# A change to a kernel

A Trainium2 kernel in Tile. Each change is traced through the code before it is run; then its result is given, and at the end why.

## The inputs

From the reference program:

~~~python
D_MODEL = 1024
BATCH = 1
SEQ = 256
DEPTH = 2
N_MIXERS = 4
Q_BLOCK = 128
GATHER_CHUNK = 16
MAX_POS_OFFSET = 4096
MLA_HEADS = 8
MLA_NOPE = 128
MLA_ROPE = 64
MLA_V = 128
MLA_Q_RANK = 256
MLA_KV_RANK = 256
ROPE_BASE = 10000.0
MOBA_HEADS = 8
MOBA_HD = 128
MOBA_BLOCK = 256
MOBA_TOPK = 3
NSA_HEADS = 8
NSA_GROUPS = 2
NSA_HD = 128
NSA_CMP_LEN = 32
NSA_CMP_STRIDE = 16
NSA_SEL_BLOCK = 64
NSA_SEL_TOPN = 16
NSA_WINDOW = 512
NSA_FORCE_BONUS = 100.0
SB_HEADS = 8
SB_HD = 128
D_FF = 2816
CONV_W = 3
LN_EPS = 1e-5
RMS_EPS = 1e-6
NEG = -1e30
TINY = 1e-30
DEEPNORM_ALPHA = (2 * DEPTH) ** 0.25
DEEPNORM_BETA = (8 * DEPTH) ** -0.25
kernel_name = 'hybrid_mla_moba_nsa_stickbreaking_trunk'
~~~

The reference program's inputs, by name, type and shape:

~~~text
x: float32 [1, 256, 1024]
c: float32 [1, 1024]
positions: int32 [1, 256]
mod_w: float32 [2, 1024, 6144]
mod_b: float32 [2, 6144]
ln_g: float32 [2, 2, 1024]
ln_b: float32 [2, 2, 1024]
ffn_w_in: float32 [2, 1024, 5632]
ffn_conv_w: float32 [2, 3, 2816]
ffn_conv_b: float32 [2, 2816]
ffn_w_out: float32 [2, 2816, 1024]
mla_w_in: float32 [1, 1024, 576]
mla_q_norm: float32 [1, 256]
mla_w_uq: float32 [1, 256, 1536]
mla_kv_norm: float32 [1, 256]
mla_w_ukv: float32 [1, 256, 2048]
mla_w_o: float32 [1, 1024, 1024]
moba_w_in: float32 [1, 1024, 3072]
moba_w_o: float32 [1, 1024, 1024]
nsa_w_in: float32 [0, 1024, 2584]
nsa_cmp_pos: float32 [0, 2, 32, 128]
nsa_cmp_w1: float32 [0, 2, 4096, 128]
nsa_cmp_w2: float32 [0, 2, 128, 128]
nsa_w_o: float32 [0, 1024, 1024]
sb_w_in: float32 [0, 1024, 3072]
sb_w_o: float32 [0, 1024, 1024]
~~~

## The kernel

This version passes the check below. Parts that the changes do not touch are left out, as marked.

~~~python
import math
from collections import deque
from contextlib import ExitStack
import concourse.bass as bass
import concourse.tile as tile
from concourse import mybir
from concourse.masks import make_identity
from concourse._compat import with_exitstack
F32 = mybir.dt.float32
F32R = mybir.dt.float32r
BF16 = mybir.dt.bfloat16
I32 = mybir.dt.int32
AF = mybir.ActivationFunctionType
ALU = mybir.AluOpType
PSUM = bass.MemoryType.PSUM
P = 128
D = 1024
S = 256
NJ = D // P
H = 8
DFF = 2816
NF = DFF // P
ALPHA = math.sqrt(2.0)
LN_EPS = 1e-5
RMS_EPS = 1e-6
ROPE_BASE = 10000.0
MASKED = -1e30
FAR = 1e38
MLA_SCALE = 192.0 ** -0.5
MOBA_SCALE = 128.0 ** -0.5
SLOPES = [2.0 ** -(h + 1) for h in range(H)]
INV_2PI = 1.0 / (2.0 * math.pi)
MAGIC = 12582912.0
# ... lines 34 to 36 left out
PI_SAFE = 3.1415925
OFF_MODB = 0
OFF_LNG = 96
OFF_LNB = 128
OFF_CW = 160
OFF_CB = OFF_CW + 2 * 3 * NF
OFF_QN = OFF_CB + 2 * NF
OFF_KN = OFF_QN + 2
NPAR = OFF_KN + 2
class InOrder:
    def __init__(self, tc, engine):
        self.tc, self.engine, self.last = tc, engine, None
    def __getattr__(self, name):
        f = getattr(self.engine, name)
        def call(*args, **kw):
            b = f(*args, **kw)
            if self.last is not None:
                self.tc.add_manual_dep(
                    b.ins, self.last.name,
                    mybir.DependencyInfo(mybir.DependencyClass.NoSync, mybir.DependencyReason.DATA),
                    reason="issue order")
            self.last = b.ins
            return b
        return call
@with_exitstack
def trunk_kernel(ctx: ExitStack, tc: tile.TileContext, xT, c_col, pos_row, pos_col, par, cst, mod,
                 w_mla_in, w_uqn, w_uqr, w_uk, w_uv, w_mla_o, w_qk, w_v, w_moba_o, w_f1, w_f2, out):
    nc = tc.nc
    V, A, T, Q = (InOrder(tc, e) for e in (nc.vector, nc.scalar, nc.tensor, nc.sync))
    G = nc.gpsimd
    RAWS = 4
    PIECES = 7
    HALF = 1024
    FINE = 512
    one = ctx.enter_context(tc.tile_pool(name="one", bufs=1))
    raws = ctx.enter_context(tc.tile_pool(name="raws", bufs=RAWS))
    wts = ctx.enter_context(tc.tile_pool(name="wts", bufs=PIECES))
    act = ctx.enter_context(tc.tile_pool(name="act", bufs=2))
    tmp = ctx.enter_context(tc.tile_pool(name="tmp", bufs=2))
    psy = ctx.enter_context(tc.tile_pool(name="psy", bufs=5, space=PSUM))
    psm = ctx.enter_context(tc.tile_pool(name="psm", bufs=3, space=PSUM))
    def table(func, ready):
        d = tmp.tile([P, 1], F32, name="tab", tag="tab")
        A.activation(d[0:1], ready[0:1, 0:1], func)
    modc2 = one.tile([P, 2, 6, 2, NJ], F32, name="modc2")
    modc = one.tile([P, 2, 6, NJ], F32, name="modc")
    cb = one.tile([P, NJ, P], F32, name="cb")
    cbf = cb.rearrange("p j n -> p (j n)")
    units = []
    for li in range(2):
        for a, b in ((1, 0), (2, 2), (4, 3), (5, 5)):
            if a == b:
                units += [(li, a, 2 * k, a, 2 * k + 1) for k in range(4)]
            else:
                units += [(li, a, j, b, j) for j in range(NJ)]
    def mod_quarter(u, raw, n):
        li, p0, j0, p1, j1 = units[u]
        k, b = n // 2, n % 2
        pp, jj = ((p0, j0), (p1, j1))[k]
        junk = tmp.tile([P, 512], BF16, name="junk", tag="junk")
        hs = slice(b * 512, (b + 1) * 512)
        V.scalar_tensor_tensor(junk, raw[:, k * D + b * 512:k * D + (b + 1) * 512], 1.0, cbf[:, hs],
                               op0=ALU.mult, op1=ALU.mult, accum_out=modc2[:, li, pp, b, jj:jj + 1])
        if n < 3:
            return
        if (li, p0) == (0, 1):
            for pp in (p0, p1):
                V.tensor_add(modc[:, li, pp, j0:j0 + 1], modc2[:, li, pp, 0, j0:j0 + 1],
                             modc2[:, li, pp, 1, j0:j0 + 1])
        elif j1 == NJ - 1:
            for pp in sorted({p0, p1}):
                V.tensor_add(modc[:, li, pp], modc2[:, li, pp, 0], modc2[:, li, pp, 1])
    class Load:
        def __init__(self, src, unit=None):
            self.src, self.unit, self.raw, self.wh, self.wl = src, unit, None, [None, None], [None, None]
    loads = []
    issued = [0]
    vq, aq = deque(), deque()
    def plan_weight(src):
        ld = Load(src)
        loads.append(ld)
        i = len(loads) - 1
        for p in range(2):
            aq.append((i, p))
            for b in range(HALF // FINE):
                vq.append((i, p, b))
        return ld
    next_unit = [0]
    def plan_mod(n=1):
        for _ in range(n):
            u = next_unit[0]
            next_unit[0] += 1
            loads.append(Load(mod[u], u))
            for k in range(4):
                vq.append((len(loads) - 1, 0, k))
    def issue(upto):
        while issued[0] < len(loads) and issued[0] <= upto:
            ld = loads[issued[0]]
            ld.raw = raws.tile([P, 2 * HALF], F32, name="raw", tag="raw")
            Q.dma_start(ld.raw, ld.src)
            issued[0] += 1
    AHEAD = 2
    def ahead():
        done = set(aq)
        return len({x[:2] for x in vq if loads[x[0]].unit is None and x[:2] not in done})
    def split_hi(n=1):
        for _ in range(n):
            if not aq or ahead() >= AHEAD:
                return
            i, p = aq.popleft()
            issue(i + RAWS - 1)
            ld = loads[i]
            ld.wh[p] = wts.tile([P, HALF], F32R, name="wh", tag="wh")
            ld.wl[p] = wts.tile([P, HALF], F32R, name="wl", tag="wl")
            A.copy(ld.wh[p], ld.raw[:, p * HALF:(p + 1) * HALF])
    def fill(n=1):
        for _ in range(n):
            if not vq:
                return
            i, p, b = vq.popleft()
            ld = loads[i]
            if ld.unit is not None:
                issue(i + RAWS - 1)
                mod_quarter(ld.unit, ld.raw, b)
                continue
            if aq and aq[0] == (i, p):
                split_hi()
            if b == 0:
                split_hi()
            o = b * FINE
            V.tensor_sub(ld.wl[p][:, o:o + FINE], ld.raw[:, p * HALF + o:p * HALF + o + FINE],
                         ld.wh[p][:, o:o + FINE].bitcast(F32))
    def todo(ld, p=1):
        i = loads.index(ld)
        last = 3 if ld.unit is not None else HALF // FINE - 1
        return sum(1 for x in vq if x <= (i, 0 if ld.unit is not None else p, last))
    def need(ld, p=1):
        fill(todo(ld, p))
    def mm3(ps, wh, wl, xh, xl, start, stop):
        T.matmul(ps, wh, xh, start=start, stop=False)
        T.matmul(ps, wl, xh, start=False, stop=False)
        T.matmul(ps, wh, xl, start=False, stop=stop)
    cc = one.tile([P, NJ], F32, name="cc")
    Q.dma_start(cc, c_col)
    plan_mod(1)
    issue(0)
    par_sb = one.tile([P, NPAR], F32, name="par_sb")
    Q.dma_start(par_sb, par)
    def modb(li, pp, j0=0, j1=NJ):
        o = OFF_MODB + (li * 6 + pp) * NJ
        return par_sb[:, o + j0:o + j1]
    def lng(li, k):
        o = OFF_LNG + (li * 2 + k) * NJ
        return par_sb[:, o:o + NJ]
    def lnb(li, k):
        o = OFF_LNB + (li * 2 + k) * NJ
        return par_sb[:, o:o + NJ]
    r = one.tile([P, NJ, S], F32, name="r")
    z = one.tile([P, NJ, S], F32, name="z")
# ... lines 196 to 198 left out
    def load_in(k):
        iraw[k] = raws.tile([P, 2, 576], F32, name="iraw", tag="raw")
        Q.dma_start(iraw[k], w_mla_in[k])
    load_in(0)
    posi = tmp.tile([P, S], I32, name="posi", tag="t")
    posci = one.tile([P, 2], I32, name="posci")
    cst_sb = one.tile([P, 2], F32, name="cst_sb")
    ident = one.tile([P, P], F32, name="ident")
    make_identity(nc, ident)
    eps_ln = one.tile([P, 1], F32, name="eps_ln")
    G.memset(eps_ln, LN_EPS)
    eps_rms = one.tile([P, 1], F32, name="eps_rms")
    G.memset(eps_rms, RMS_EPS)
    meanw = one.tile([P, P], F32, name="meanw")
    G.memset(meanw, 1.0 / D)
    meanr = one.tile([P, P], F32, name="meanr")
    G.memset(meanr, 1.0 / 256)
    swap = one.tile([P, P], F32, name="swap")
# ... lines 217 to 220 left out
    mask = one.tile([P, 384], F32, name="mask")
# ... lines 222 to 225 left out
    ce = one.tile([P, NJ], F32, name="ce")
    A.activation(ce, cc, AF.Exp, scale=-1.0)
    V.tensor_scalar(ce, ce, 1.0, None, op0=ALU.add)
    V.reciprocal(ce, ce)
    V.tensor_mul(ce, ce, cc)
    for hf in range(2):
        ps = psm.tile([P, 4, P], F32, name="cps", tag="mm")
# ... lines 233 to 235 left out
    hin = act.tile([P, NJ, S], F32, name="hin", tag="hh")
    cqp = psy.tile([P, 2, S], F32, name="cqp", tag="y")
    ckp = psy.tile([P, 2, S], F32, name="ckp", tag="y")
    krp = psy.tile([P, S], F32, name="krp", tag="y")
    gb0 = one.tile([P, 2, NJ], F32, name="gb0")
    mb1 = one.tile([P, NJ], F32, name="mb1")
    sin_t = one.tile([P, S], F32, name="sin_t")
    cos_t = one.tile([P, S], F32, name="cos_t")
    posb = one.tile([P, S], F32, name="posb")
    posc = one.tile([P, 2], F32, name="posc")
    def rotary():
        ang = tmp.tile([P, S], F32, name="ang", tag="g")
        V.tensor_copy(posb, posi)
        V.tensor_copy(posc, posci)
        V.tensor_scalar(ang, posb, cst_sb[:, 0:1], None, op0=ALU.mult)
        for dst, turn, quarter in ((sin_t, 0.0, 0.0), (cos_t, 0.25, math.pi / 2)):
            n = tmp.tile([P, S], F32, name="n", tag="t")
            V.tensor_scalar(n, ang, INV_2PI, turn, op0=ALU.mult, op1=ALU.add)
            V.tensor_scalar(n, n, MAGIC, None, op0=ALU.add)
            V.tensor_scalar(n, n, MAGIC, None, op0=ALU.subtract)
            V.scalar_tensor_tensor(dst, n, -PI2_A, ang, op0=ALU.mult, op1=ALU.add)
            V.scalar_tensor_tensor(dst, n, -PI2_B, dst, op0=ALU.mult, op1=ALU.add)
            V.scalar_tensor_tensor(dst, n, -PI2_C, dst, op0=ALU.mult, op1=ALU.add)
            if quarter:
                V.tensor_scalar(dst, dst, quarter, None, op0=ALU.add)
            V.tensor_scalar(dst, dst, PI_SAFE, -PI_SAFE, op0=ALU.min, op1=ALU.max)
            A.activation(dst, dst, AF.Sin)
        V.tensor_scalar(sin_t, sin_t, cst_sb[:, 1:2], None, op0=ALU.mult)
        table(AF.Abs_reciprocal_sqrt, sin_t)
    wuqr = act.tile([P, 2, 512], F32, name="wuqr", tag="k", bufs=1)
    wuqn = act.tile([P, 2, D], F32, name="wuqn", tag="v", bufs=1)
    lat = act.tile([P, 4, S], F32, name="lat", tag="hl")
    wuk = act.tile([P, 2, D], F32, name="wuk", tag="hh")
    wuv = act.tile([P, 2, D], F32, name="wuv", tag="hl")
    for j in range(NJ):
        if j + 1 < NJ:
            plan_mod(1)
            issue(j + 1)
        if j == 0:
            Q.dma_start(posi, pos_row.to_broadcast([P, S]))
            Q.dma_start(cst_sb, cst)
            Q.dma_start(posci, pos_col)
        if j == 1:
            Q.dma_start(z[:, 4:8], xT[:, 4:8])
        if j % 2 == 0 and j < NJ - 2:
            load_in(j // 2 + 1)
        if j == NJ - 2:
            Q.dma_start(wuqr, w_uqr)
            Q.dma_start(wuqn, w_uqn)
        k = j % 2
        raw = iraw[j // 2]
        if k == 0:
            krw = tmp.tile([P, 2, 2, 64], F32, name="krw", tag="krw", bufs=1)
            G.tensor_copy(krw, raw[:, :, 512:576].unsqueeze(2).to_broadcast([P, 2, 2, 64]))
        fill(4)
        if j == 0:
            V.tensor_scalar(mb1, modb(0, 1), 1.0, None, op0=ALU.add)
        V.tensor_add(gb0[:, 0, j:j + 1], modc[:, 0, 1, j:j + 1], mb1[:, j:j + 1])
        V.tensor_add(gb0[:, 1, j:j + 1], modc[:, 0, 0, j:j + 1], modb(0, 0, j, j + 1))
        A.activation(hin[:, j], z[:, j], AF.Identity, scale=gb0[:, 0, j:j + 1], bias=gb0[:, 1, j:j + 1])
        A.mul(r[:, j], z[:, j], ALPHA)
        for i in range(5):
            ps = cqp[:, i] if i < 2 else (ckp[:, i - 2] if i < 4 else krp)
            w = raw[:, k, i * P:(i + 1) * P] if i < 4 else krw[:, k].rearrange("p a b -> p (a b)")
            T.matmul(ps, w, hin[:, j], start=(j == 0 and i in (0, 2, 4)), stop=(j == NJ - 1 and i in (1, 3, 4)))
        if j == 2:
            rotary()
    def rsqrt(dst, v, eps, then=None, between=None):
        n = dst.shape[1]
        tg = "y" if n > 2 else "ys"
        y = tmp.tile([P, n], F32, name="y", tag=tg)
        y2 = tmp.tile([P, n], F32, name="y2", tag=tg)
        A.activation(y, v, AF.Abs_reciprocal_sqrt, bias=eps, scale=1.0)
        if then is not None:
            table(then, y)
        if between is not None:
            between()
        V.tensor_mul(y2, y, y)
        V.scalar_tensor_tensor(y2, v, eps, y2, op0=ALU.add, op1=ALU.mult)
        V.tensor_scalar(y2, y2, -0.5, 1.5, op0=ALU.mult, op1=ALU.add)
        V.tensor_mul(dst, y, y2)
    CUTS = ((0, P), (P, 384))
    class Head:
        def __init__(self, h, qk, v, oh, ol):
            self.h, self.qk, self.v, self.oh, self.ol = h, qk, v, oh, ol
        def scores(self):
            self.ps = ps = psy.tile([P, 384], F32, name="sps", tag="y")
            for i, (q, k) in enumerate(self.qk):
                T.matmul(ps[:, 0:P], q[:, 0:P], k[:, 0:P], start=(i == 0), stop=False)
                T.matmul(ps[:, P:384], q[:, P:S], k, start=False, stop=(i == len(self.qk) - 1))
        def softmax(self, bias, scale=None):
            ps = self.ps
            self.p = s = zf[:, (self.h % 5) * 384:(self.h % 5 + 1) * 384]
            st = tmp.tile([P, 8], F32, name="st", tag="st", bufs=4)
            for i, (a, b) in enumerate(CUTS):
                V.tensor_tensor_reduce(s[:, a:b], ps[:, a:b], bias[:, a:b],
                                       1.0 if scale is None else scale[:, i:i + 1], -3e38,
                                       op0=ALU.add, op1=ALU.max, accum_out=st[:, i:i + 1])
            V.tensor_scalar(st[:, 2:4], st[:, 0:2], -1.0, None, op0=ALU.mult)
            for i, (a, b) in enumerate(CUTS):
                A.activation(s[:, a:b], s[:, a:b], AF.Exp, bias=st[:, 2 + i:3 + i], scale=1.0,
                             accum_out=st[:, 4 + i:5 + i])
            self.st = st
        def normalise(self):
            st, s = self.st, self.p
            V.reciprocal(st[:, 6:8], st[:, 4:6])
            for i, (a, b) in enumerate(CUTS):
                V.tensor_scalar(s[:, a:b], s[:, a:b], st[:, 6 + i:7 + i], None, op0=ALU.mult)
        def turn(self):
            tp = psy.tile([P, 384], F32, name="tps", tag="y")
            for i in range(3):
                T.transpose(tp[:, i * P:(i + 1) * P], self.p[:, i * P:(i + 1) * P], ident)
            self.pT = tmp.tile([P, 384], F32, name="pT", tag="pT", bufs=2)
            A.copy(self.pT, tp)
        def weigh(self):
            v, pT, h = self.v, self.pT, self.h
            self.po = po = psy.tile([P, S], F32, name="po", tag="y")
            T.matmul(po, v[:, 0], pT[:, 0:S], start=True, stop=False)
            T.matmul(po[:, P:S], v[:, 1], pT[:, S:384], start=False, stop=True)
            A.copy(self.oh[:, h], po)
        def rest(self):
            V.tensor_sub(self.ol[:, self.h], self.po, self.oh[:, self.h].bitcast(F32))
    class Norm:
        def __init__(self, li, k):
            self.li, self.k = li, k
        def begin(self):
            self.gate = one.tile([P, NJ], F32, name="gate", tag="gate", bufs=2)
            pp = 2 if self.k == 0 else 5
            V.tensor_add(self.gate, modc[:, self.li, pp], modb(self.li, pp))
            self.acc = tmp.tile([P, 2, S], F32, name="acc", tag="acc", bufs=1)
        def chunks(self, js, pss, between=None):
            acc, sqs = self.acc, {}
            for j, ps in zip(js, pss):
                V.scalar_tensor_tensor(z[:, j], ps, self.gate[:, j:j + 1], r[:, j], op0=ALU.mult, op1=ALU.add)
                if j:
                    sqs[j] = tmp.tile([P, S], F32, name="sq", tag="sq")
                A.activation(sqs[j] if j else acc[:, 1], z[:, j], AF.Square)
            if between is not None:
                between()
            for j in js:
                if 0 < j < NJ - 1:
                    V.tensor_add(acc[:, 0], z[:, 0] if j == 1 else acc[:, 0], z[:, j])
            for j in js:
                if 0 < j < NJ - 1:
                    V.tensor_add(acc[:, 1], acc[:, 1], sqs[j])
                if j == NJ - 2:
                    self.st = psm.tile([P, 2, S], F32, name="stp", tag="mm")
                if j == NJ - 1:
                    T.matmul(self.st[:, 0], meanw, acc[:, 0], start=True, stop=False)
                    T.matmul(self.st[:, 1], meanw, acc[:, 1], start=False, stop=False)
                    T.matmul(self.st[:, 0], meanw, z[:, j], start=False, stop=False)
                    T.matmul(self.st[:, 1], meanw, sqs[j], start=False, stop=True)
        def columns(self):
            li, k = self.li, self.k
            s_, t_, l2 = (4, 3, li) if k == 0 else (1, 0, li + 1)
            self.cols = cols = one.tile([P, 4, NJ], F32, name="cols", tag="cols", bufs=2)
            V.tensor_add(cols[:, 0], modc[:, l2, s_], modb(l2, s_))
            V.tensor_scalar(cols[:, 0], cols[:, 0], 1.0, None, op0=ALU.add)
            V.tensor_mul(cols[:, 1], cols[:, 0], lnb(li, k))
            V.tensor_add(cols[:, 1], cols[:, 1], modc[:, l2, t_])
            V.tensor_add(cols[:, 1], cols[:, 1], modb(l2, t_))
            V.tensor_mul(cols[:, 0], cols[:, 0], lng(li, k))
            V.tensor_scalar(cols[:, 2], lng(li, k), ALPHA, None, op0=ALU.mult)
            V.tensor_scalar(cols[:, 3], lnb(li, k), ALPHA, None, op0=ALU.mult)
        def centre(self, js):
            for j in js:
                V.tensor_sub(z[:, j], z[:, j], self.st[:, 0])
        def scale(self, then):
            m2 = tmp.tile([P, S], F32, name="m2", tag="m2", bufs=1)
            self.rstd = tmp.tile([P, S], F32, name="rstd", tag="rstd", bufs=1)
            A.activation(m2, self.st[:, 0], AF.Square)
            self.centre((0, 1))
            V.scalar_tensor_tensor(m2, m2, -1.0, self.st[:, 1], op0=ALU.mult, op1=ALU.add)
            rsqrt(self.rstd, m2, eps_ln, then, lambda: self.centre((2,)))
        def next_input(self):
            cols = self.cols
            nh = act.tile([P, NJ, S], F32R, name="nh", tag="hh")
            nl = act.tile([P, NJ, S], F32R, name="nl", tag="hl")
# ... lines 414 to 416 left out
            for j in range(NJ):
                V.tensor_mul(z[:, j], z[:, j], self.rstd)
                A.activation(nh[:, j], z[:, j], AF.Identity, bias=cols[:, 1, j:j + 1], scale=cols[:, 0, j:j + 1])
                t = tmp.tile([P, S], F32, name="t", tag="t")
# ... lines 421 to 426 left out
        def residual(self, j):
            A.activation(r[:, j], z[:, j], AF.Identity, bias=self.cols[:, 3, j:j + 1], scale=self.cols[:, 2, j:j + 1])
# ... lines 429 to 444 left out
    class OutProj:
        def __init__(self, tiles, oh, ol, norm):
            self.tiles, self.oh, self.ol, self.norm, self.ps = tiles, oh, ol, norm, {}
        def piece(self, i, p):
            ld = self.tiles[i]
            need(ld, p)
            if i not in self.ps:
                if i < 3:
                    ps = psy.tile([P, 2, S], F32, name="wops", tag="y")
                    self.ps[i] = [ps[:, 0], ps[:, 1]]
                else:
                    self.ps[i] = [psy.tile([P, S], F32, name="wops", tag="y") for _ in range(2)]
            wh = ld.wh[p].rearrange("p (h n) -> p h n", h=4)
            wl = ld.wl[p].rearrange("p (h n) -> p h n", h=4)
            for c in range(2):
                cs = slice(c * P, (c + 1) * P)
                for h in range(4):
                    mm3(self.ps[i][c], wh[:, h, cs], wl[:, h, cs], self.oh[:, 4 * p + h], self.ol[:, 4 * p + h],
                        start=(p == 0 and h == 0 and (c == 0 or i == 3)),
                        stop=(p == 1 and h == 3 and (c == 1 or i == 3)))
        def sums(self, i, between=None):
            if i < 3:
                self.norm.chunks((2 * i, 2 * i + 1), self.ps[i], between)
            else:
                self.norm.chunks((6,), self.ps[i][:1])
                self.norm.chunks((7,), self.ps[i][1:])
    class Ffn:
        LAG = 3
        TAIL = 4
        def __init__(self, li, mods):
            self.li = li
            self.w1, self.w2 = {}, {}
            for f in range(NF):
                self.w1[f] = plan_weight(w_f1[li, f])
                if f >= self.LAG and (f - self.LAG) % 2 == 0:
                    self.w2[(f - self.LAG) // 2] = plan_weight(w_f2[li, (f - self.LAG) // 2])
                plan_mod(mods.get(f, 0))
            self.w2[NF // 2 - 1] = plan_weight(w_f2[li, NF // 2 - 1])
        def target(self, f):
            g = f - self.LAG
            if g >= 0 and g % 2 == 0:
                return self.w2[g // 2], 0
            if g >= 0 and f % 2 == 0 and f - 1 >= self.LAG and False:
                return self.w2[g // 2], 1
            return self.w1[f], 1
        def inproj(self, fs, arrive=None, step=None):
            ps = [psm.tile([P, 2, S], F32, name="abps", tag="mm") for _ in fs]
# ... lines 492 to 504 left out
        def outproj(self, f, ds):
            ld = self.w2[f // 2]
            need(ld, f % 2)
            wh, wl = ld.wh[f % 2], ld.wl[f % 2]
            for d in ds:
                mm3(self.y(d), wh[:, d * P:(d + 1) * P], wl[:, d * P:(d + 1) * P],
                    self.gh[:, f % 8], self.gl[:, f % 8], start=(f == 0 and (d % 2 == 0 or d == 7)),
                    stop=(f == NF - 1 and (d % 2 == 1 or d == 6)))
        def y(self, d):
            return self.yb[d // 2][:, d % 2] if d < 6 else self.yb[d - 3]
        def post(self, f, ps, n):
# ... lines 516 to 519 left out
            t1 = tmp.tile([P, S], F32, name="t1", tag="t")
# ... lines 521 to 532 left out
            g = tmp.tile([P, S], F32, name="g", tag="g")
# ... lines 534 to 540 left out
        def run(self, before, norm):
            LAG, TAIL = self.LAG, self.TAIL
            arrive = before.next_input()
            ps = None
            self.hh = self.hl = None
            def first():
                for j in arrive:
                    self.hh, self.hl = before.out
                    yield j
            self.yb = None
            ps = self.inproj((0, 1), first())
            self.yb = [psy.tile([P, 2, S], F32, name="ffy", tag="y") for _ in range(3)]
            self.yb += [psy.tile([P, S], F32, name="ffy", tag="y") for _ in range(2)]
            self.gh = act.tile([P, NJ, S], F32R, name="gh", tag="hh")
            self.gl = act.tile([P, NJ, S], F32R, name="gl", tag="hl")
# ... lines 556 to 559 left out
            for f in range(2, NF):
                ps = self.inproj((f,))[0]
                n = todo(*self.target(f + 1)) if f + 1 < NF else todo(self.w2[NF // 2 - 1], 1)
                n = self.post(*waiting, n) if waiting is not None else n
                for j in range(max(0, 2 * (f - 3)), min(NJ, 2 * (f - 2))):
                    before.residual(j)
                fill(n)
                waiting = f, ps
                if f >= LAG and f - LAG < NF - TAIL:
                    self.outproj(f - LAG, range(8))
            self.post(*waiting, 0)
            done = NF - TAIL
            norm.begin()
            for d in range(4):
                for ff in range(done, NF - 1):
                    self.outproj(ff, [d])
            for d in (0, 2):
# ... lines 577 to 589 left out
    Q.dma_start(wuk, w_uk)
    plan_mod(1)
    issue(9)
    Q.dma_start(wuv, w_uv)
    plan_mod(2)
    for i in range(4):
        wo_loads.append(plan_weight(w_mla_o[i]))
        plan_mod(2)
    ffn0 = Ffn(0, {f: 1 for f in range(4, 20)})
    for i in range(2):
        A.activation(lat[:, i], cqp[:, i], AF.Identity, scale=par_sb[:, OFF_QN + i:OFF_QN + i + 1])
    rkp = psm.tile([P, S], F32, name="rkp", tag="mm")
    def low_rank(w, base, b0):
        ps = psm.tile([P, 2, S], F32, name="lrp", tag="mm")
        for b in range(2):
            for k in range(2):
                o = (b0 + b) * P
                T.matmul(ps[:, b], w[:, k, o:o + P], lat[:, base + k], start=(b == 0 and k == 0),
                         stop=(b == 1 and k == 1))
        return ps
    def rope_mul(src):
        n = src.shape[1]
        m = tmp.tile([P, 2, 2, S], F32, name="rm", tag="rm", bufs=1)
        V.tensor_mul(m[:, 0, 0:n], src, cos_t.unsqueeze(1).to_broadcast([P, n, S]))
        V.tensor_mul(m[:, 1, 0:n], src, sin_t.unsqueeze(1).to_broadcast([P, n, S]))
        return m
    def rope_add(dst, m):
        n = dst.shape[1]
        ps = psm.tile([P, n, S], F32, name="swp", tag="mm")
        T.matmul(ps, ident, m[:, 0, 0:n], start=True, stop=False)
        T.matmul(ps, swap, m[:, 1, 0:n], start=False, stop=True)
        A.copy(dst, ps)
    q = act.tile([P, H, S], F32, name="q", tag="q", bufs=1)
    qr = act.tile([P, 4, S], F32, name="qr", tag="qr", bufs=1)
    kr = one.tile([P, 1, S], F32, name="kr")
    rk = tmp.tile([P, S], F32, name="rk", tag="rstd", bufs=1)
    rq = one.tile([P, 2], F32, name="rq")
    sqk = [tmp.tile([P, S], F32, name="sq", tag="sq") for _ in range(2)]
    for i in range(2):
        A.activation(sqk[i], ckp[:, i], AF.Square)
    mk = rope_mul(krp.unsqueeze(1))
    psr = low_rank(wuqr, 0, 0)
    for i in range(2):
        T.matmul(rkp, meanr, sqk[i], start=(i == 0), stop=(i == 1))
    rope_add(kr, mk)
    rsqrt(rk, rkp, eps_rms)
    for i in range(2):
        V.scalar_tensor_tensor(lat[:, 2 + i], ckp[:, i], par_sb[:, OFF_KN + i:OFF_KN + i + 1], rk,
                               op0=ALU.mult, op1=ALU.mult)
    m0 = rope_mul(psr)
    psr = low_rank(wuqr, 0, 2)
    sqq = [tmp.tile([P, S], F32, name="sq", tag="sq") for _ in range(2)]
    for i in range(2):
        A.activation(sqq[i], cqp[:, i], AF.Square)
    rope_add(qr[:, 0:2], m0)
    m1 = rope_mul(psr)
    rqp = psm.tile([P, 2], F32, name="rqp", tag="mm")
    for i in range(2):
        for t_ in range(2):
            T.matmul(rqp[:, t_:t_ + 1], sqq[i][:, t_ * P:(t_ + 1) * P], meanr[:, 0:1], start=(i == 0 and t_ == 0),
                     stop=(i == 1 and t_ == 1))
    for h in range(0, H, 2):
        A.copy(q[:, h:h + 2], low_rank(wuqn, 0, h))
        if h == 0:
            rsqrt(rq, rqp, eps_rms, AF.Exp)
            V.tensor_scalar(rq, rq, MLA_SCALE, None, op0=ALU.mult)
            rope_add(qr[:, 2:4], m1)
        fill(3)
    kk = act.tile([P, H, S], F32, name="kk", tag="k", bufs=1)
    for h in range(0, H, 2):
        A.copy(kk[:, h:h + 2], low_rank(wuk, 2, h))
        fill(3)
    v = act.tile([P, 2, D], F32, name="v", tag="v", bufs=1)
    oh = act.tile([P, NJ, S], F32R, name="oh", tag="hh")
    ol = act.tile([P, NJ, S], F32R, name="ol", tag="hl")
    heads = []
    for h in range(H):
        po = (h % 2) * 64
        heads.append(Head(h, [(q[:, h], kk[:, h]), (qr[po:po + 64, h // 2], kr[po:po + 64, 0])],
                          v[:, :, h * P:(h + 1) * P], oh, ol))
    heads[0].scores()
# ... lines 671 to 673 left out
    for hf in range(2):
        for t_ in range(2):
            ps = psm.tile([P, 512], F32, name="vps", tag="mm")
            for k in range(2):
                T.matmul(ps, lat[:, 2 + k, t_ * P:(t_ + 1) * P], wuv[:, k, hf * 512:(hf + 1) * 512],
                         start=(k == 0), stop=(k == 1))
            A.copy(v[:, t_, hf * 512:(hf + 1) * 512], ps)
            if t_ == 0 and hf == 0:
                heads[0].normalise()
                heads[1].normalise()
            fill(2)
    norm = Norm(0, 0)
    proj = OutProj(wo_loads, oh, ol, norm)
    for h in range(2, H + 3):
        if h < H:
            heads[h].scores()
            heads[h].softmax(mask, rq)
        if h < H + 2:
            heads[h - 2].turn()
        if h >= 3:
            heads[h - 3].weigh()
        if h < H:
            fill(1)
            heads[h].normalise()
        elif h < H + 2:
            proj.piece(h - H, 0)
        if h >= 3:
            heads[h - 3].rest()
        fill(1)
    table(AF.Abs_reciprocal_sqrt, heads[7].pT)
    norm.begin()
    for i in range(4):
        if i >= 2:
            proj.piece(i, 0)
        proj.piece(i, 1)
        proj.sums(i, (lambda: fill(3)) if i < 3 else None)
        if i < 3:
            fill(3)
    norm.columns()
    before, norm = norm, Norm(0, 1)
    need(ffn0.w1[1], 0)
    qk_loads, v_loads = [], []
    ffn0.run(before, norm)
    for hp in range(4):
        v_loads.append(plan_weight(w_v[hp]))
        for i in range(2):
            qk_loads.append(plan_weight(w_qk[2 * hp + i]))
        plan_mod(2)
    wo_loads = [plan_weight(w_moba_o[i]) for i in range(4)]
    ffn1 = Ffn(1, {f: 1 for f in range(4, 8)})
    norm.columns()
    dist = one.tile([P, 384], F32, name="dist")
# ... lines 726 to 731 left out
    before, norm = norm, Norm(1, 0)
    arrive = before.next_input()
    q = act.tile([P, H, S], F32, name="q", tag="q", bufs=1)
    kk = act.tile([P, H, S], F32, name="kk", tag="k", bufs=1)
    v = act.tile([P, 2, D], F32, name="v", tag="v", bufs=1)
    hh = hl = None
    def vmm(ps, ld, j):
        need(ld, j // 4)
        wh, wl = ld.wh[j // 4], ld.wl[j // 4]
        o = (j % 4) * S
        for t_ in range(2):
            ts = slice(t_ * P, (t_ + 1) * P)
            T.matmul(ps[:, t_], hh[:, j, ts], wh[:, o:o + S], start=(j == 0 and t_ == 0), stop=False)
            T.matmul(ps[:, t_], hh[:, j, ts], wl[:, o:o + S], start=False, stop=False)
            T.matmul(ps[:, t_], hl[:, j, ts], wh[:, o:o + S], start=False, stop=(j == NJ - 1 and t_ == 1))
    def qmm(ps, ld, j):
        need(ld, j // 4)
        wh, wl = ld.wh[j // 4], ld.wl[j // 4]
        for c in range(2):
            o = (j % 4) * S + c * P
            mm3(ps[:, c], wh[:, o:o + P], wl[:, o:o + P], hh[:, j], hl[:, j],
                start=(j == 0 and c == 0), stop=(j == NJ - 1 and c == 1))
    def v_out(hp, ps):
        A.copy(v[:, :, hp * S:(hp + 1) * S], ps)
    def qk_out(h, ps):
        A.mul(q[:, h], ps[:, 0], MOBA_SCALE)
        A.copy(kk[:, h], ps[:, 1])
    biases = {}
    def make_bias(h):
        biases[h] = tmp.tile([P, 384], F32, name="bias", tag="bias")
        A.mul(biases[h], dist, -SLOPES[h])
    ps3 = [psm.tile([P, 2, S], F32, name="pps", tag="mm") for _ in range(2)]
    ps3.append(psy.tile([P, 2, S], F32, name="pps", tag="y"))
# ... lines 765 to 770 left out
    for _ in arrive:
        pass
    oh = act.tile([P, NJ, S], F32R, name="oh", tag="hh")
    ol = act.tile([P, NJ, S], F32R, name="ol", tag="hl")
# ... lines 775 to 779 left out
    proj = OutProj(wo_loads, oh, ol, norm)
    def project(mm, ld, fills):
        ps = psm.tile([P, 2, S], F32, name="pps", tag="mm")
        for j in range(NJ):
            mm(ps, ld, j)
        fill(fills)
        return ps
    for j in range(NJ):
        before.residual(j)
    for hp in range(1, 4):
        a, b = heads[2 * hp - 2], heads[2 * hp - 1]
        a.scores()
        fill(3)
        make_bias(2 * hp - 1)
        ps = project(vmm, v_loads[hp], 0)
        a.softmax(biases[2 * hp - 2])
        fill(3)
        a.normalise()
        fill(2)
# ... lines 799 to 802 left out
        ps = project(qmm, qk_loads[2 * hp], 0)
        b.softmax(biases[2 * hp - 1])
        fill(3)
        b.normalise()
        fill(4)
# ... lines 808 to 810 left out
        ps = project(qmm, qk_loads[2 * hp + 1], 0)
        a.rest()
        fill(6)
# ... lines 814 to 819 left out
    a.softmax(biases[6])
    proj.piece(0, 0)
    a.normalise()
    b.scores()
# ... lines 824 to 829 left out
    a.rest()
    table(AF.Abs_reciprocal_sqrt, b.pT)
    proj.piece(2, 0)
    b.weigh()
    b.rest()
    norm.begin()
    for i in range(4):
        if i >= 3:
            proj.piece(i, 0)
        proj.piece(i, 1)
        proj.sums(i, (lambda: fill(2)) if i < 3 else None)
        if i < 3:
            fill(2)
    norm.columns()
    before, norm = norm, Norm(1, 1)
    need(ffn1.w1[1], 0)
    ffn1.run(before, norm)
    norm.output()
def kernel(**inputs):
# ... lines 849 to 852 left out
    def cols(v):
        return np.moveaxis(v.reshape(v.shape[:-1] + (v.shape[-1] // P, P)), -1, 0).reshape(P, -1)
    def ktile(w, n):
        k, m = w.shape
        return w.reshape(k // P, P, m // n, n).transpose(2, 1, 0, 3)
# ... lines 858 to 860 left out
    mods = []
    for li in range(2):
# ... lines 863 to 870 left out
    def kmaj(w):
        w = w.reshape(2, P, -1)
        return w.transpose(1, 0, 2).reshape(P, -1)
# ... lines 874 to 877 left out
    cst = np.stack([np.tile(freq, 4), np.tile(np.repeat(np.array([1.0, -1.0], np.float32), 32), 2)], axis=1)
# ... lines 879 to 903 left out
    for k, v in feeds.items():
        arrays[f"in_{k}_dram"] = v
        args[k] = nc.dram_tensor(f"in_{k}_dram", v.shape, mybir.dt.from_np(v.dtype), kind="ExternalInput").ap()
    args["out"] = nc.dram_tensor("out_0_dram", (P, NJ, S), F32, kind="ExternalOutput").ap()
# ... lines 908 to 913 left out
~~~

## The check

Each version is built for the chip and then run in the instruction-level simulator with its race detector on. The run must end, and the outputs must be finite and agree with the reference within bounds. A version can fail by a data race, a semaphore race, a deadlock, NaN or inf, wrong values, a read of memory that it has not written, or a refusal by the build. The simulator fills memory that was never written with NaN and refuses most reads of bytes that still belong to an earlier tile. Tile gives a tile its slot at its first write; tiles of one tag take their slots in the order in which the code first writes them, while other ready work may be reordered; a deadlock over slots is found when the kernel is built. The race detector takes semaphore waits and drains, with what follows from them, as order. Queue order serves between TensorE's matmuls and transposes, except in the row-tile case below; on another engine it does not order a compute instruction's write after an earlier compute instruction's read, whatever the distance. It also counts as data races, when nothing orders them, two engines on one PSUM bank and 32-partition quadrant, reads included; two matmuls from different row tiles of one tiling mode into one bank and quadrant; and two Pool instructions in which different Q7 cores both read or both write the same 16 partitions, the cores being counted from each operand's start partition. A wait on an engine's compute instruction covers its earlier compute instructions. Most reads of SBUF or PSUM bytes last written under another tensor's name are refused, padding included.

## Change 1, to the kernel above

~~~diff
--- before.py
+++ after.py
@@ -67,7 +67,6 @@
     RAWS = 4
     PIECES = 7
     HALF = 1024
-    FINE = 512
     one = ctx.enter_context(tc.tile_pool(name="one", bufs=1))
     raws = ctx.enter_context(tc.tile_pool(name="raws", bufs=RAWS))
     wts = ctx.enter_context(tc.tile_pool(name="wts", bufs=PIECES))
@@ -78,7 +77,6 @@
     def table(func, ready):
         d = tmp.tile([P, 1], F32, name="tab", tag="tab")
         A.activation(d[0:1], ready[0:1, 0:1], func)
-    modc2 = one.tile([P, 2, 6, 2, NJ], F32, name="modc2")
     modc = one.tile([P, 2, 6, NJ], F32, name="modc")
     cb = one.tile([P, NJ, P], F32, name="cb")
     cbf = cb.rearrange("p j n -> p (j n)")
@@ -89,37 +87,24 @@
                 units += [(li, a, 2 * k, a, 2 * k + 1) for k in range(4)]
             else:
                 units += [(li, a, j, b, j) for j in range(NJ)]
-    def mod_quarter(u, raw, n):
+    def mod_half(u, raw, n):
         li, p0, j0, p1, j1 = units[u]
-        k, b = n // 2, n % 2
-        pp, jj = ((p0, j0), (p1, j1))[k]
-        junk = tmp.tile([P, 512], BF16, name="junk", tag="junk")
-        hs = slice(b * 512, (b + 1) * 512)
-        V.scalar_tensor_tensor(junk, raw[:, k * D + b * 512:k * D + (b + 1) * 512], 1.0, cbf[:, hs],
-                               op0=ALU.mult, op1=ALU.mult, accum_out=modc2[:, li, pp, b, jj:jj + 1])
-        if n < 3:
-            return
-        if (li, p0) == (0, 1):
-            for pp in (p0, p1):
-                V.tensor_add(modc[:, li, pp, j0:j0 + 1], modc2[:, li, pp, 0, j0:j0 + 1],
-                             modc2[:, li, pp, 1, j0:j0 + 1])
-        elif j1 == NJ - 1:
-            for pp in sorted({p0, p1}):
-                V.tensor_add(modc[:, li, pp], modc2[:, li, pp, 0], modc2[:, li, pp, 1])
+        pp, jj = ((p0, j0), (p1, j1))[n]
+        junk = tmp.tile([P, D], BF16, name="junk", tag="junk", bufs=1)
+        V.scalar_tensor_tensor(junk, raw[:, n * D:(n + 1) * D], 1.0, cbf, op0=ALU.mult, op1=ALU.mult,
+                               accum_out=modc[:, li, pp, jj:jj + 1])
     class Load:
         def __init__(self, src, unit=None):
             self.src, self.unit, self.raw, self.wh, self.wl = src, unit, None, [None, None], [None, None]
     loads = []
     issued = [0]
-    vq, aq = deque(), deque()
+    vq, aq, mq = deque(), deque(), deque()
     def plan_weight(src):
         ld = Load(src)
         loads.append(ld)
-        i = len(loads) - 1
         for p in range(2):
-            aq.append((i, p))
-            for b in range(HALF // FINE):
-                vq.append((i, p, b))
+            aq.append((len(loads) - 1, p))
+            vq.append((len(loads) - 1, p))
         return ld
     next_unit = [0]
     def plan_mod(n=1):
@@ -127,24 +112,31 @@
             u = next_unit[0]
             next_unit[0] += 1
             loads.append(Load(mod[u], u))
-            for k in range(4):
-                vq.append((len(loads) - 1, 0, k))
+            for k in range(2):
+                mq.append((len(loads) - 1, k))
     def issue(upto):
         while issued[0] < len(loads) and issued[0] <= upto:
+            old = issued[0] - RAWS
+            while mq and mq[0][0] <= old:
+                mods()
+            while vq and vq[0][0] <= old:
+                fill()
+            if issued[0] - RAWS != old:
+                continue
             ld = loads[issued[0]]
             ld.raw = raws.tile([P, 2 * HALF], F32, name="raw", tag="raw")
             Q.dma_start(ld.raw, ld.src)
             issued[0] += 1
+    def issue_ahead():
+        first = min([x[0][0] for x in (vq, mq) if x], default=len(loads))
+        issue(first + RAWS - 1)
     AHEAD = 2
-    def ahead():
-        done = set(aq)
-        return len({x[:2] for x in vq if loads[x[0]].unit is None and x[:2] not in done})
     def split_hi(n=1):
         for _ in range(n):
-            if not aq or ahead() >= AHEAD:
+            if not aq or len(vq) - len(aq) >= AHEAD:
                 return
             i, p = aq.popleft()
-            issue(i + RAWS - 1)
+            issue(i)
             ld = loads[i]
             ld.wh[p] = wts.tile([P, HALF], F32R, name="wh", tag="wh")
             ld.wl[p] = wts.tile([P, HALF], F32R, name="wl", tag="wl")
@@ -153,23 +145,24 @@
         for _ in range(n):
             if not vq:
                 return
-            i, p, b = vq.popleft()
-            ld = loads[i]
-            if ld.unit is not None:
-                issue(i + RAWS - 1)
-                mod_quarter(ld.unit, ld.raw, b)
-                continue
+            i, p = vq[0]
             if aq and aq[0] == (i, p):
                 split_hi()
-            if b == 0:
-                split_hi()
-            o = b * FINE
-            V.tensor_sub(ld.wl[p][:, o:o + FINE], ld.raw[:, p * HALF + o:p * HALF + o + FINE],
-                         ld.wh[p][:, o:o + FINE].bitcast(F32))
+            vq.popleft()
+            split_hi()
+            ld = loads[i]
+            V.tensor_sub(ld.wl[p], ld.raw[:, p * HALF:(p + 1) * HALF], ld.wh[p].bitcast(F32))
+            issue_ahead()
+    def mods(n=1):
+        for _ in range(n):
+            if not mq:
+                return
+            i, k = mq.popleft()
+            issue(i)
+            mod_half(loads[i].unit, loads[i].raw, k)
+            issue_ahead()
     def todo(ld, p=1):
-        i = loads.index(ld)
-        last = 3 if ld.unit is not None else HALF // FINE - 1
-        return sum(1 for x in vq if x <= (i, 0 if ld.unit is not None else p, last))
+        return sum(1 for x in vq if x <= (loads.index(ld), p))
     def need(ld, p=1):
         fill(todo(ld, p))
     def mm3(ps, wh, wl, xh, xl, start, stop):
@@ -287,7 +280,7 @@
         if k == 0:
             krw = tmp.tile([P, 2, 2, 64], F32, name="krw", tag="krw", bufs=1)
             G.tensor_copy(krw, raw[:, :, 512:576].unsqueeze(2).to_broadcast([P, 2, 2, 64]))
-        fill(4)
+        mods(2)
         if j == 0:
             V.tensor_scalar(mb1, modb(0, 1), 1.0, None, op0=ALU.add)
         V.tensor_add(gb0[:, 0, j:j + 1], modc[:, 0, 1, j:j + 1], mb1[:, j:j + 1])
@@ -471,14 +464,14 @@
     class Ffn:
         LAG = 3
         TAIL = 4
-        def __init__(self, li, mods):
+        def __init__(self, li, units):
             self.li = li
             self.w1, self.w2 = {}, {}
             for f in range(NF):
                 self.w1[f] = plan_weight(w_f1[li, f])
                 if f >= self.LAG and (f - self.LAG) % 2 == 0:
                     self.w2[(f - self.LAG) // 2] = plan_weight(w_f2[li, (f - self.LAG) // 2])
-                plan_mod(mods.get(f, 0))
+                plan_mod(units.get(f, 0))
             self.w2[NF // 2 - 1] = plan_weight(w_f2[li, NF // 2 - 1])
         def target(self, f):
             g = f - self.LAG
@@ -564,6 +557,7 @@
                 for j in range(max(0, 2 * (f - 3)), min(NJ, 2 * (f - 2))):
                     before.residual(j)
                 fill(n)
+                mods(2 if f >= 4 else 0)
                 waiting = f, ps
                 if f >= LAG and f - LAG < NF - TAIL:
                     self.outproj(f - LAG, range(8))
@@ -654,11 +648,11 @@
             rsqrt(rq, rqp, eps_rms, AF.Exp)
             V.tensor_scalar(rq, rq, MLA_SCALE, None, op0=ALU.mult)
             rope_add(qr[:, 2:4], m1)
-        fill(3)
+        mods(1)
     kk = act.tile([P, H, S], F32, name="kk", tag="k", bufs=1)
     for h in range(0, H, 2):
         A.copy(kk[:, h:h + 2], low_rank(wuk, 2, h))
-        fill(3)
+        mods(1)
     v = act.tile([P, 2, D], F32, name="v", tag="v", bufs=1)
     oh = act.tile([P, NJ, S], F32R, name="oh", tag="hh")
     ol = act.tile([P, NJ, S], F32R, name="ol", tag="hl")
@@ -681,7 +675,8 @@
             if t_ == 0 and hf == 0:
                 heads[0].normalise()
                 heads[1].normalise()
-            fill(2)
+            mods(1)
+            fill(1)
     norm = Norm(0, 0)
     proj = OutProj(wo_loads, oh, ol, norm)
     for h in range(2, H + 3):
@@ -693,22 +688,20 @@
         if h >= 3:
             heads[h - 3].weigh()
         if h < H:
-            fill(1)
+            mods(1)
             heads[h].normalise()
         elif h < H + 2:
             proj.piece(h - H, 0)
         if h >= 3:
             heads[h - 3].rest()
-        fill(1)
     table(AF.Abs_reciprocal_sqrt, heads[7].pT)
     norm.begin()
     for i in range(4):
         if i >= 2:
             proj.piece(i, 0)
         proj.piece(i, 1)
-        proj.sums(i, (lambda: fill(3)) if i < 3 else None)
-        if i < 3:
-            fill(3)
+        proj.sums(i, (lambda: mods(2)) if i < 3 else None)
+        mods(1 if i < 3 else 0)
     norm.columns()
     before, norm = norm, Norm(0, 1)
     need(ffn0.w1[1], 0)
@@ -789,28 +782,28 @@
     for hp in range(1, 4):
         a, b = heads[2 * hp - 2], heads[2 * hp - 1]
         a.scores()
-        fill(3)
         make_bias(2 * hp - 1)
         ps = project(vmm, v_loads[hp], 0)
         a.softmax(biases[2 * hp - 2])
-        fill(3)
+        fill(2)
         a.normalise()
-        fill(2)
+        mods(1)
         v_out(hp, ps)
         b.scores()
         a.turn()
         make_bias(2 * hp)
         ps = project(qmm, qk_loads[2 * hp], 0)
         b.softmax(biases[2 * hp - 1])
-        fill(3)
+        fill(2)
         b.normalise()
-        fill(4)
+        mods(2)
         qk_out(2 * hp, ps)
         a.weigh()
         b.turn()
         ps = project(qmm, qk_loads[2 * hp + 1], 0)
         a.rest()
-        fill(6)
+        fill(2)
+        mods(2)
         b.weigh()
         qk_out(2 * hp + 1, ps)
         b.rest()
@@ -837,9 +830,7 @@
         if i >= 3:
             proj.piece(i, 0)
         proj.piece(i, 1)
-        proj.sums(i, (lambda: fill(2)) if i < 3 else None)
-        if i < 3:
-            fill(2)
+        proj.sums(i, (lambda: (fill(2), mods(1))) if i < 3 else None)
     norm.columns()
     before, norm = norm, Norm(1, 1)
     need(ffn1.w1[1], 0)
~~~

### Trace

1. Hunks in order.
- `FINE` and `modc2` go.
- `mod_half` writes `modc` directly; `junk` becomes [P, D] BF16 with one buffer.
- A third queue `mq` holds mod halves; `vq` holds whole weight pieces.
- `issue` may call `mods()` and `fill()`; `issue_ahead` is new.
- `split_hi`, `fill`, `todo` are rewritten, and `mods` is new.
- The first loop uses `mods(2)`. `Ffn.__init__` renames an argument, and `run` gains `mods(2 if f >= 4 else 0)`.
- The MLA section, heads loop and `OutProj` loop get new `mods`/`fill` counts, and so does MoBA.
- Tags touched: `raw` (4 slots), `wh` and `wl` (7 slots each), `junk`.

2. `mod_half` operands. The input is `raw[:, n*D:(n+1)*D]`, 1024 columns, and `cbf` is 8*128 = 1024. The accumulator column is [P,1] of `modc`. Every column is written once, so dropping the add loses nothing. `junk` grows from two buffers of 1 KiB to one of 2 KiB, so space does not grow. Both writes of `junk` come from VectorE under Tile's tracking. Closed.

3. Could `issue` recurse badly or leave `raw` None? `issue_ahead` computes `first + RAWS - 1`, so the largest load it issues has `old = first - 1`, and neither queue holds anything that early. Recursion stops there. If the inner call issued the load, `if issued[0] - RAWS != old: continue` rechecks. `mods` runs `issue(i)` before `mod_half`. Closed.

4. First loop. At j=0, load 0 is issued, load 1 is planned and issued, and `mods(2)` takes (0,0),(0,1). At j=7, it takes (7,0),(7,1). The old `fill(4)` took the same load per trip, so the interleaving with `iraw` tiles in tag `raw` keeps its order of writers and readers. Closed.

5. Load numbering. The first loop and the `plan_mod(1)` before it plan 8 units. Printed code plans 1+2+8 more before `ffn0`, then 16 there, 8 for MoBA and 4 in `ffn1`: 47. `units` has 48, and `issue(9)` implies load 9 exists; so one `plan_mod(1)` sits in the left-out lines before `Q.dma_start(wuk, w_uk)`. Mod loads are therefore 8 to 11, weights 12, 15, 18, 21 (`w_mla_o`), and mods 13, 14, 16, 17, 19, 20, 22, 23. `ffn0` starts: w1[0]=24, w1[1]=25, w1[2]=26, w1[3]=27, w2[0]=28, w1[4]=29, mod 30, w1[5]=31, w2[1]=32, mod 33.

6. Are the mod columns ready for `norm.begin()` and `norm.columns()`? Halves before `ffn0`: 12 units, 24 halves. Calls: 4 (q) + 4 (kk) + 4 (v) + 6 (heads h=2..7) = 18. Gate units 8..11 need 8 halves, done by `begin`. The `OutProj` loop adds (2+1)*3 = 9, giving 27. All 24 are done before `columns`. That closes the stale-column question, but it leaves three halves spent on loads 30, 30 and 33.

7. Weight pieces up to `OutProj`. The four `fill(1)` calls in the v loop process 12a, 12b, 15a, 15b. The second `split_hi()` in each fill runs one ahead, so `wh` tiles 1..5 are 12a, 12b, 15a, 15b, 18a. Mods reach (19,1) after the heads loop, and loads through 21 are issued.

8. i=0: `mods(2)` takes load 20. `mods(1)` takes (22,0), whose `issue(22)` has `old = 18`, so 18a and 18b are filled, splitting 18b (tile 6) and 21a (tile 7). `issue_ahead` then gives loads 22..24. i=1 takes (22,1),(23,0),(23,1). There is no slot pressure yet.

9. i=2: `piece(2,0)` and `piece(2,1)` are traced, so tiles 1..6 have all their readers. Then `mods(2)` pops (30,0) and calls `issue(30)` with 25 loads issued:
- old=21: fills 21a, 21b; splits 21b (tile 8), 24a (9).
- loads 25..27 go out; old=24: splits 24b (10), 25a (11).
- old=25: splits 25b (12), 26a (13).
- old=26: splits 26b (14), 27a (15).
The second half (30,1) forces nothing.

10. Does tile 14 or 15 already lock up? They need the slots of tiles 7 and 8 (21a, 21b), read by `piece(3,0)` and `piece(3,1)`. Those are TensorE instructions whose `oh`, `ol`, `wh`, `wl` are produced earlier, and no unfinished later ScalarE work stands before them. TensorE can run ahead and release both. This part does not lock.

11. Still i=2, `mods(1 if i < 3 else 0)` pops (33,0) and calls `issue(33)` with 31 loads issued:
- old=27: fills 27a, splitting 27b (tile 16); fills 27b, splitting 28a (17).
- old=28: 28b (18), 29a (19).
- old=29: 29b (20), 31a (21).
`AHEAD` does not stop this: each fill pops `vq`, making `len(vq) - len(aq)` zero before `split_hi()`.

12. With 7 slots, tile 16's first write, `A.copy(ld.wh[p], ...)` for 27b, needs a ninth release among tiles 1..15. Tiles 1..8 are freed by the output projection. Tile 9 is 24a, and tiles 9..15 all belong to `ffn0.w1[0..3]`, last read by `inproj` inside `ffn0.run`. `inproj` is partly left out, but its input is `hh`, produced by `before.next_input()`, whose printed line `A.activation(nh[:, j], z[:, j], AF.Identity, ...)` writes it.

13. Can that activation pass the blocked copy? `A` is `InOrder`: each ScalarE instruction gets a manual dependency on the previous one. The activation of `nh` is traced after the copy into tile 16, so it cannot be scheduled before it. The cycle: copy 27b waits for the release of an `ffn0.w1` tile; that release waits for `inproj` matmuls; they wait for `nh`; `nh` waits behind copy 27b. VectorE joins it, since the subtraction for 27b reads `wh` of tile 16 and the remaining `chunks` work for j=6,7 follows it on `V`. No reordering of other ready work breaks this.

14. Remaining places. `run` adds `mods(2)` per f, and MoBA adds more forced fills; both sit behind the cycle above. No illegal operand or unwritten read appeared in the printed lines.

15. Weighing: the slot cycle is fixed by the traced order and holds on every schedule. The forecast is that the build's scheduler finds no slot for the 16th `wh` tile and reports a deadlock before any simulation.

Verdict before the run: it deadlocks (chance of passing: 4 in 100).

### Result

The version deadlocked.

~~~text
DeadlockException: Deadlock detected!
Tile wh_992 (needed by I-994, InstTensorCopy from kernel.py::52) is waiting for a slot of tag 'wh' (without tag= or offset=, a tile's tag is its name) of pool 'wts' (bufs=7); all of that tag's slots are held by wh_944, wh_954, wh_958, wh_964, wh_968, wh_974, wh_978.
Tile raw_1010 (needed by I-1011, InstDMACopy from kernel.py::52) is waiting for a slot of tag 'raw' (without tag= or offset=, a tile's tag is its name) of pool 'raws' (bufs=4); all of that tag's slots are held by raw_1000, raw_952, raw_962, raw_972.
If the tiles on a line above must be live at the same time, raise bufs= for their tag or give some of them another tag.
  line 899, in kernel: with tile.TileContext(nc) as tc:
~~~

## Trying a fix

Steps 11 to 13 hold: `wh_992` is the copy of 27b, and `wh_944` to `wh_978` are the seven `ffn0.w1` tiles. `mods` must refuse a load that would force weight fills; MoBA's surplus `mods(2)` and `mods(1)` would repeat this at load 103. Load 23 needs a later call.

~~~diff
--- before.py
+++ after.py
@@ -158,5 +158,8 @@
             if not mq:
                 return
-            i, k = mq.popleft()
+            i, k = mq[0]
+            if vq and vq[0][0] <= i - RAWS:
+                return
+            mq.popleft()
             issue(i)
             mod_half(loads[i].unit, loads[i].raw, k)
@@ -702,5 +705,5 @@
         proj.piece(i, 1)
         proj.sums(i, (lambda: mods(2)) if i < 3 else None)
-        mods(1 if i < 3 else 0)
+        mods(1 if i < 3 else 2)
     norm.columns()
     before, norm = norm, Norm(0, 1)
~~~

Loads 30 and 103 are now refused until their weights are filled, so no extra `wh` tile precedes its readers. Load 22 moves to i=2 and the second half of 23 to i=3, before `norm.columns()`. From f=4 on, each mod lies behind filled weights. Calls inside `issue` concern issued loads and cannot be refused. The risk is a refusal that leaves a `modc` column late, likely only if left-out fills differ. Chance of passing: 85 in 100.

The patched version passed the check.

The run confirms the guard in `mods` and the larger last count together, neither alone, and not on a chip. The patch cures the fault. It gives up running a mod half while a weight four or more loads before it is unfilled. That load 103 "would repeat this" rests partly on left-out MoBA lines, and no run tested it. Load 103 alone forces splits up to 100a, the seventh `ffn1` tile. A refused call is silent, so `norm.begin()` and `norm.columns()` still rely on call counts; a check that their units are done belongs there.

## Why change 1 failed

The deciding rule is from the code and the message: with seven slots and a fixed ScalarE order, a split may not take a slot whose readers need a later ScalarE result. Before the change, mod quarters and weight pieces shared `vq` in load order, so a mod could not overtake a weight, and `issue` forced no fills.

On a chip. The build stops while the instructions are being ordered, so no program exists and nothing reaches a chip.

The trace in hindsight. Steps 9 to 13 decided it and hold. Step 5 inferred one `plan_mod(1)` in left-out lines, since the printed calls give 47 of 48 units; the message names no loads, but its seven held tiles fit that numbering. Step 12 relied on the partly hidden `inproj` and `next_input`, and the held tiles support it. The failing build stopped before the instructions of step 14's later `mods` calls. The patched version passed with those calls in place, under the guard.

To carry over. When a helper that issues loads is allowed to force splits of later weights, count the pieces split before their first readers against the pool's buffers, and check whether the in-order engine that splits them must also produce those readers' input.
